# A change to a kernel

A Trainium2 kernel in Tile. Each change is traced through the code before it is run; then its result is given, and at the end why.

## The inputs

From the reference program:

~~~python
D_MODEL = 1024
BATCH = 1
SEQ = 4096
DEPTH = 1
ATTN_WIDTH = D_MODEL // 2
HGRN_WIDTH = D_MODEL - ATTN_WIDTH
MIX_WIDTH = ATTN_WIDTH + HGRN_WIDTH
ATTN_HEAD_DIM = 64
ATTN_HEADS = ATTN_WIDTH // ATTN_HEAD_DIM
HGRN_EXPAND = 128
HGRN_HEADS = HGRN_WIDTH // HGRN_EXPAND
DILATED_PATTERNS = ((128, 1), (512, 4), (2048, 16))
ATTN_BLOCK = 128
ROPE_THETA = 500000.0
ROPE_DIMS = ATTN_HEAD_DIM // 4
HGRN_CHUNK = 64
NORM_EPS = 1e-6
IN_COLS = 4 * ATTN_WIDTH + 4 * HGRN_WIDTH
kernel_name = "hymba_dilated_attn_hgrn2_hybrid"
_first_inputs = setup_inputs
_narrow_inputs = setup_inputs
_drawn_inputs = setup_inputs
def setup_inputs(seed: int = 0) -> dict:
    key = jax.random.key(seed)
    ks = jax.random.split(key, 10)
    x = jax.random.normal(ks[0], (BATCH, SEQ, D_MODEL), jnp.float32)
    offset = jax.random.randint(ks[1], (BATCH, 1), 0, 4096, dtype=jnp.int32)
    positions = (offset + jnp.arange(SEQ, dtype=jnp.int32)[None, :]).astype(jnp.int32)
    w_in = jax.random.normal(ks[2], (DEPTH, D_MODEL, IN_COLS), jnp.float32) * D_MODEL ** -0.5
    w_out = jax.random.normal(ks[3], (DEPTH, MIX_WIDTH, D_MODEL), jnp.float32) * MIX_WIDTH ** -0.5
    mix_norm_w = 1.0 + 0.02 * jax.random.normal(ks[4], (DEPTH, D_MODEL), jnp.float32)
    attn_out_norm_w = 1.0 + 0.02 * jax.random.normal(ks[5], (DEPTH, ATTN_WIDTH), jnp.float32)
    hgrn_out_norm_w = 1.0 + 0.02 * jax.random.normal(ks[6], (DEPTH, HGRN_WIDTH), jnp.float32)
    hgrn_lb_raw = 0.1 * jax.random.normal(ks[7], (DEPTH + 1, HGRN_WIDTH), jnp.float32)
    final_norm_w = 1.0 + 0.02 * jax.random.normal(ks[8], (D_MODEL,), jnp.float32)
    return {"x": x, "positions": positions, "w_in": w_in, "w_out": w_out,
            "mix_norm_w": mix_norm_w, "attn_out_norm_w": attn_out_norm_w,
            "hgrn_out_norm_w": hgrn_out_norm_w, "hgrn_lb_raw": hgrn_lb_raw,
            "final_norm_w": final_norm_w}
def setup_inputs(seed=0):
    import zlib
    import numpy as np
    out = dict(_first_inputs(seed))
    spreads = {}
    factors = {}
    for name, (base, spread) in spreads.items():
        noise = np.random.default_rng([zlib.crc32(name.encode()), seed]).standard_normal(out[name].shape)
        drawn = base * np.exp(spread * noise) if base else spread * noise
        out[name] = __import__('jax').numpy.asarray(drawn.astype(out[name].dtype))
    for name, factor in factors.items():
        out[name] = (out[name] * factor).astype(out[name].dtype)
    return out
def setup_inputs(seed=0):
    out = dict(_narrow_inputs(seed))
    wider = {'mix_norm_w': 3.6,
     'attn_out_norm_w': 8.65,
     'hgrn_out_norm_w': 8.59,
     'hgrn_lb_raw': 12.0,
     'final_norm_w': 3.37}
    for name, times in wider.items():
        mean = out[name].mean()
        out[name] = (mean + times * (out[name] - mean)).astype(out[name].dtype)
    return out
def setup_inputs(seed=0):
    import zlib
    import numpy as np
    out = dict(_drawn_inputs(seed))
    spreads = {}
    factors = {}
    for name, (base, spread) in spreads.items():
        noise = np.random.default_rng([zlib.crc32(name.encode()), seed]).standard_normal(out[name].shape)
        drawn = base * np.exp(spread * noise) if base else spread * noise
        out[name] = __import__('jax').numpy.asarray(drawn.astype(out[name].dtype))
    for name, factor in factors.items():
        out[name] = (out[name] * factor).astype(out[name].dtype)
    return out
~~~

## The kernel

This version passes the check below.

~~~python
from contextlib import ExitStack
import numpy as np
import concourse.bacc as bacc
import concourse.bass as bass
import concourse.tile as tile
from concourse import mybir
from concourse._compat import with_exitstack
from concourse.bass_utils import run_bass_kernel_spmd
F32 = mybir.dt.float32
F32R = mybir.dt.float32r
I32 = mybir.dt.int32
U8 = mybir.dt.uint8
AF = mybir.ActivationFunctionType
ALU = mybir.AluOpType
AX = mybir.AxisListType
PSUM = bass.MemoryType.PSUM
DRAM = bass.MemoryType.DRAM
S = 4096
D = 1024
NB = 32
KT = 8
NH = 8
EPS = 1e-6
NEG = -1e30
TWO_PI = 6.283185307179586
C1 = 6.28125
C2 = float(np.float32(1.9353071795e-03))
C3 = TWO_PI - C1 - C2
MAGIC = 12582912.0
BIG = 1.0e19
ORDER = ["A0", "A1", "A2", "A3", "H0", "H1", "H2", "H3"]
def cols(t, r, d, j, n, p=slice(None)):
    return t[p].rearrange("p (g r u) -> p r g u", r=d, u=8)[:, r, 16 * j : 16 * (j + n)]
@with_exitstack
def layer(ctx: ExitStack, tc: tile.TileContext, x, xT, xP, pos, w_in, w_out, nw, anw, hnw, lbraw, fnw,
          ident_in, mask_in, trih_in, invf_in, out):
    nc = tc.nc
    V, A, G, T = nc.vector, nc.scalar, nc.gpsimd, nc.tensor
    dma = nc.sync.dma_start
    const = ctx.enter_context(tc.tile_pool(name="const", bufs=1))
    dram = ctx.enter_context(tc.tile_pool(name="scratch", bufs=1, space=DRAM))
    ps_p = ctx.enter_context(tc.tile_pool(name="ps_p", bufs=2, space=PSUM))
    ps_t = ctx.enter_context(tc.tile_pool(name="ps_t", bufs=3, space=PSUM))
    ps_o = ctx.enter_context(tc.tile_pool(name="ps_o", bufs=1, space=PSUM))
    ps_h = ctx.enter_context(tc.tile_pool(name="ps_h", bufs=1, space=PSUM))
    qk_d = [dram.tile([128, 4, S], F32, name=f"qk_d{p}") for p in range(4)]
    v_d = [dram.tile([S, 2, 128], F32, name=f"v_d{p}") for p in range(4)]
    sg_d = dram.tile([S, 512], F32, name="sg_d")
    y_d = dram.tile([S, D], F32, name="y_d")
    ml_d = dram.tile([NH, 2, 2, S], F32, name="ml_d")
    omlb_d = dram.tile([1, 512], F32, name="omlb_d")
    rstd_d = dram.tile([1, S], F32, name="rstd_d")
    ident = const.tile([128, 128], F32, name="ident")
    mask = const.tile([128, 3, 256], F32, name="mask")
    trih = const.tile([128, 128], F32, name="trih")
    caus = const.tile([128, 128], U8, name="caus")
    nwt = const.tile([128, KT], F32, name="nwt")
    nnwt = const.tile([128, KT], F32, name="nnwt")
    mid = ExitStack()
    wp = mid.enter_context(tc.tile_pool(name="wp", bufs=8))
    xp = mid.enter_context(tc.tile_pool(name="xp", bufs=2))
    one = ExitStack()
    p1p = one.enter_context(tc.tile_pool(name="p1p", bufs=4))
    rcos = const.tile([128, NB, 8], F32, name="rcos")
    rsin = const.tile([128, NB, 8], F32, name="rsin")
    ssq = const.tile([128, NB], F32, name="ssq")
    rstd = const.tile([128, NB], F32, name="rstd")
    rstdn = const.tile([128, NB], F32, name="rstdn")
    dma(nwt, nw)
    V.tensor_scalar(nnwt, nwt, -1.0, None, op0=ALU.mult)
    def rotary_tables():
        su = p1p
        pt = su.tile([128, NB], I32, name="pt", bufs=1)
        pf = su.tile([128, NB], F32, name="pf", bufs=1)
        inv = su.tile([128, 8], F32, name="inv", bufs=1)
        dma(pt, pos)
        dma(inv, invf_in)
        V.tensor_copy(pf, pt)
        ang = su.tile([128, NB, 8], F32, name="ang", bufs=1)
        kk = su.tile([128, NB, 8], F32, name="kk", bufs=1)
        wrap = su.tile([128, NB, 8], F32, name="wrap", bufs=1)
        G.tensor_tensor(ang, pf.unsqueeze(2).to_broadcast([128, NB, 8]), inv.unsqueeze(1).to_broadcast([128, NB, 8]),
                        op=ALU.mult)
        G.tensor_scalar(kk, ang, 1.0 / TWO_PI, MAGIC, op0=ALU.mult, op1=ALU.add)
        G.tensor_scalar(kk, kk, MAGIC, None, op0=ALU.subtract)
        for c in (C1, C2, C3):
            V.scalar_tensor_tensor(ang, kk, -c, ang, op0=ALU.mult, op1=ALU.add)
        lim = 3.1415925
        G.tensor_scalar(kk, ang, TWO_PI / 4, None, op0=ALU.add)
        G.tensor_scalar(wrap, kk, TWO_PI / 2, -TWO_PI, op0=ALU.is_gt, op1=ALU.mult)
        G.tensor_tensor(kk, kk, wrap, op=ALU.add)
        for t in (ang, kk):
            G.tensor_scalar(t, t, lim, -lim, op0=ALU.min, op1=ALU.max)
        A.activation(rsin, ang, AF.Sin)
        A.activation(rcos, kk, AF.Sin)
    def constants():
        for t, src in ((ident, ident_in), (mask, mask_in), (trih, trih_in)):
            dma(t, src)
        V.tensor_scalar(caus, trih, 0.0, None, op0=ALU.is_gt)
    def lower_bounds():
        lb = p1p.tile([4, 2, 128], F32, name="lb", bufs=1)
        mx = p1p.tile([4, 128], F32, name="lbm", bufs=1)
        dma(lb, lbraw.rearrange("t (h e) -> h t e", h=4))
        V.tensor_max(mx, lb[:, 0], lb[:, 1])
        for t in range(2):
            V.tensor_sub(lb[:, t], lb[:, t], mx)
        A.activation(lb, lb, AF.Exp)
        V.tensor_add(mx, lb[:, 0], lb[:, 1])
        V.reciprocal(mx, mx)
        V.tensor_mul(mx, mx, lb[:, 1])
        dma(omlb_d.rearrange("o (h e) -> (o h) e", h=4), mx)
    def rsqrt(pool, u, n, scale, eps, tag):
        m = pool.tile([128, n], F32, name=tag + "m")
        V.tensor_scalar(m, u, scale, eps, op0=ALU.mult, op1=ALU.add)
        r = pool.tile([128, n], F32, name=tag + "r")
        A.activation(r, m, AF.Ln)
        A.activation(r, r, AF.Exp, scale=-0.5)
        q = pool.tile([128, n], F32, name=tag + "q")
        V.tensor_mul(q, r, r)
        V.tensor_mul(q, q, m)
        V.tensor_scalar(q, q, -0.5, 1.5, op0=ALU.mult, op1=ALU.add)
        V.tensor_mul(r, r, q)
        return r
    def after(i, j):
        tc.add_manual_dep(i.ins, j.ins.name, mybir.DependencyInfo(mybir.DependencyClass.NoSync, mybir.DependencyReason.DATA),
                          reason="order of accumulation groups in a bank")
    def fetch_w(g, k, rp, tag, bufs):
        raw = rp.tile([128, 512], F32, name=tag, bufs=bufs)
        dma(raw, w_in[g, k])
        return raw
    def load_w(g, wp, n, rp, tag, bufs, raws=()):
        for k in range(KT):
            raw = raws[k] if k < len(raws) else fetch_w(g, k, rp, tag, bufs)
            hi = wp.tile([128, 512], F32R, name="whi", bufs=n)
            lo = wp.tile([128, 512], F32R, name="wlo", bufs=n)
            if ORDER[g][0] == "H":
                parts = ((slice(0, 128), nnwt), (slice(128, 512), nwt))
            else:
                parts = ((slice(0, 512), nwt),)
            for c, s in parts:
                A.activation(hi[:, c], raw[:, c], AF.Copy, scale=s[:, k : k + 1])
                V.scalar_tensor_tensor(lo[:, c], raw[:, c], s[:, k : k + 1], hi[:, c].bitcast(F32),
                                       op0=ALU.mult, op1=ALU.subtract)
            yield hi, lo
    def load_x(b, lo_eng):
        res = []
        with tc.high_priority():
            for h in range(2):
                raw = xp.tile([128, 512], F32, name="raw", bufs=3)
                dma(raw, xT[b, :, h * 512 : (h + 1) * 512])
                hi = xp.tile([128, 512], F32R, name="xhi", bufs=4)
                lo = xp.tile([128, 512], F32R, name="xlo", bufs=4)
                A.activation(hi, raw, AF.Copy)
                lo_eng.tensor_tensor(lo, raw, hi.bitcast(F32), op=ALU.subtract)
                res.append((hi, lo))
        return res
    def project(X, W):
        ps = ps_p.tile([128, 512], F32, name="proj")
        for k in range(KT):
            hi, lo = X[k // 4]
            c = slice((k % 4) * 128, (k % 4 + 1) * 128)
            whi, wlo = W[k]
            T.matmul(ps, hi[:, c], whi, start=(k == 0), stop=False)
            T.matmul(ps, hi[:, c], wlo, start=False, stop=False)
            T.matmul(ps, lo[:, c], whi, start=False, stop=(k == KT - 1))
        return ps
    def load_pair(t):
        res = []
        with tc.high_priority():
            for q in range(4):
                raw = xp.tile([128, 512], F32, name="raw", bufs=3)
                dma(raw, xP[t, :, q * 512 : (q + 1) * 512])
                hi = xp.tile([128, 512], F32R, name="xhi", bufs=4)
                lo = xp.tile([128, 512], F32R, name="xlo", bufs=4)
                A.activation(hi, raw, AF.Copy)
                G.tensor_tensor(lo, raw, hi.bitcast(F32), op=ALU.subtract)
                res.append((hi, lo))
        return res
    def accumulate(groups):
        first = None
        for k in range(KT):
            for g, (o, pairs) in enumerate(groups):
                for n, (l, r) in enumerate(pairs(k)):
                    m = T.matmul(o, l, r, start=first is None, stop=(k == KT - 1 and g == len(groups) - 1 and n == 2))
                    if first is None:
                        first = m
                    elif k == 0 and n == 0:
                        after(m, first)
    def project_T(X, W):
        ps = ps_p.tile([128, 512], F32, name="proj")
        def pairs(c):
            def f(k):
                xs = slice(k % 2 * 256, k % 2 * 256 + 256)
                (xh, xl), (wh, wl) = X[k // 2], W[k]
                return (wh[:, c], xh[:, xs]), (wh[:, c], xl[:, xs]), (wl[:, c], xh[:, xs])
            return f
        accumulate([(ps[:, 256 * n : 256 * (n + 1)], pairs(slice(128 * n, 128 * (n + 1)))) for n in range(2)])
        return ps
    def project_N(X, W):
        ps = ps_p.tile([128, 512], F32, name="proj")
        def pairs(n):
            def f(k):
                a = k % 2 * 256 + n * 128
                xs, c = slice(a, a + 128), slice(256, 512)
                (xh, xl), (wh, wl) = X[k // 2], W[k]
                return (xh[:, xs], wh[:, c]), (xh[:, xs], wl[:, c]), (xl[:, xs], wh[:, c])
            return f
        accumulate([(ps[:, 256 * n : 256 * (n + 1)], pairs(n)) for n in range(2)])
        return ps
    def row_sums(b):
        s2 = p1p.tile([128, 2], F32, name="s2")
        for h in range(2):
            xr = xp.tile([128, 512], F32, name="raw", bufs=3)
            dma(xr, x[b * 128 : (b + 1) * 128, h * 512 : (h + 1) * 512])
            A.activation(xr, xr, AF.Square, accum_out=s2[:, h : h + 1])
        V.tensor_add(ssq[:, b : b + 1], s2[:, 0:1], s2[:, 1:2])
    def row_stats(b):
        r = rsqrt(p1p, ssq[:, b : b + 1], 1, 1.0 / D, EPS, "rs")
        V.tensor_copy(rstd[:, b : b + 1], r)
    def sigm(e):
        V.tensor_scalar(e, e, BIG, 1.0, op0=ALU.min, op1=ALU.add)
        A.activation(e, e, AF.Ln)
        A.activation(e, e, AF.Exp, scale=-1.0)
    def attn_rows(pool, p, b, ps, gv, pt_):
        bs = slice(b * 128, (b + 1) * 128)
        rt = pool.tile([128, 512], F32, name="rt")
        A.activation(rt, ps, AF.Copy, scale=rstd[:, b : b + 1])
        t2 = pool.tile([128, 4, 16], F32, name="rot")
        c = rt[:, 0:256].rearrange("p (q e) -> p q e", q=4)
        sn = rsin[:, b : b + 1, :].to_broadcast([128, 4, 8])
        V.scalar_tensor_tensor(t2[:, :, 0:8], c[:, :, 8:16], -1.0, sn, op0=ALU.mult, op1=ALU.mult)
        V.tensor_mul(t2[:, :, 8:16], c[:, :, 0:8], sn)
        c4 = c[:, :, 0:16].rearrange("p q (h e) -> p q h e", h=2)
        V.tensor_mul(c4, c4, rcos[:, b : b + 1, :].unsqueeze(1).to_broadcast([128, 4, 2, 8]))
        V.tensor_add(c[:, :, 0:16], c[:, :, 0:16], t2)
        hl = pool.tile([128, 2, 128], F32R, name="hl")
        rv = rt[:, 256:384].rearrange("p (q e) -> p q e", q=2)
        V.tensor_copy(hl[:, :, 0:64], rv)
        G.tensor_tensor(hl[:, :, 64:128], rv, hl[:, :, 0:64].bitcast(F32), op=ALU.subtract)
        dma(v_d[p][bs], hl.bitcast(F32))
        for q in range(2):
            T.transpose(pt_[:, q * 128 : (q + 1) * 128], rt[:, q * 128 : (q + 1) * 128], ident)
        st = pool.tile([128, 4, 128], F32R, name="stk")
        sf = st.rearrange("p n c -> p (n c)")
        A.activation(sf[:, 0:256], pt_, AF.Copy)
        V.tensor_sub(sf[:, 256:512], pt_, sf[:, 0:256].bitcast(F32))
        dma(qk_d[p][:, :, bs], st.bitcast(F32))
        e = pool.tile([128, 128], F32, name="sg")
        A.activation(e, rt[:, 384:512], AF.Exp, scale=-1.0)
        sigm(e)
        V.tensor_mul(e, e, rt[:, 384:512])
        V.tensor_mul(e, e, gv)
        dma(sg_d[bs, p * 128 : (p + 1) * 128], e)
    hst = {}
    def load_vec(pool, name):
        p = int(name[1])
        c = slice(p * 128, (p + 1) * 128)
        v0 = pool.tile([128, 128], F32, name="gv0" + name[0], bufs=3 if name[0] == "A" else 2)
        dma(v0, (anw if name[0] == "A" else hnw)[:, c].partition_broadcast(128))
        if name[0] == "A":
            return v0
        v1 = pool.tile([128, 2], F32, name="gv1", bufs=2)
        dma(v1[:, 0:1], omlb_d[:, c].rearrange("o c -> c o"))
        V.tensor_scalar(v1[:, 1:2], v1[:, 0:1], -1.0, None, op0=ALU.mult)
        return v0, v1
    def hgrn_gates(t, ps):
        omlb, nomlb = hvec[1][:, 0:1], hvec[1][:, 1:2]
        rb = hp.tile([128, 256], F32, name="hrb", bufs=1)
        dma(rb, rstd_d[:, t * 256 : (t + 1) * 256].partition_broadcast(128))
        z = hp.tile([128, 2, 256], F32, name="hz", bufs=1)
        e = hp.tile([128, 2, 256], F32, name="he", bufs=1)
        V.tensor_tensor(z, ps.rearrange("p (a c) -> p a c", a=2), rb.unsqueeze(1).to_broadcast([128, 2, 256]), op=ALU.mult)
        A.activation(e, z, AF.Exp, scale=-1.0)
        sigm(e)
        G.tensor_tensor(z[:, 1], z[:, 1], e[:, 1], op=ALU.mult)
        cum = hp.tile([128, 256], F32, name="hcum", bufs=1)
        A.activation(cum, e[:, 0], AF.Ln, scale=nomlb, bias=1.0)
        V.tensor_tensor_scan(cum, keep, cum, 0.0, op0=ALU.mult, op1=ALU.add)
        half = hp.tile([128, 2], F32, name="hhalf", bufs=1)
        V.tensor_scalar(half, cum[:, 127:256:128], 0.5, None, op0=ALU.mult)
        for n in range(2):
            c = slice(128 * n, 128 * (n + 1))
            V.tensor_scalar(cum[:, c], cum[:, c], half[:, n : n + 1], None, op0=ALU.subtract)
        ea = hp.tile([128, 256], F32, name="hea", bufs=2)
        A.activation(ea, cum, AF.Exp)
        A.activation(cum, cum, AF.Exp, scale=-1.0)
        qd = hp.tile([128, 256], F32, name="hqd", bufs=2)
        G.tensor_tensor(qd, z[:, 1], ea, op=ALU.mult)
        kd = hp.tile([128, 256], F32, name="hkd", bufs=2)
        V.scalar_tensor_tensor(kd, e[:, 0], omlb, cum, op0=ALU.mult, op1=ALU.mult)
        return qd, kd, ea
    def hgrn_values(t, ps):
        n0 = 2 * t % 4
        if n0 == 0:
            hst["gv"] = hp.tile([128, 4, 256], F32, name="hgv", bufs=2)
            hst["ss"] = hp.tile([128, 4], F32, name="hss", bufs=2)
        gv = hst["gv"][:, n0 : n0 + 2]
        for n in range(2):
            b = 2 * t + n
            A.activation(gv[:, n], ps[:, 256 * n : 256 * (n + 1)], AF.Copy, scale=rstdn[:, b : b + 1])
        e = hp.tile([128, 2, 128], F32, name="heg", bufs=1)
        A.activation(e, gv[:, :, 0:128], AF.Exp, scale=-1.0)
        sigm(e)
        G.tensor_tensor(gv[:, :, 0:128], gv[:, :, 0:128], e, op=ALU.mult)
        G.tensor_tensor(gv[:, :, 0:128], gv[:, :, 0:128], hvec[0].unsqueeze(1).to_broadcast([128, 2, 128]), op=ALU.mult)
    def hgrn_block(hh, b, qd, kd, g):
        st = hst
        vo = st["gv"][:, b % 4, 128:256]
        p = ps_h.tile([128, 512], F32, name=f"hp{b % 2 + 1}")
        T.matmul(p[0:64, 0:128], kd[:, 0:64], qd, start=True, stop=True)
        T.matmul(p[64:128, 64:128], kd[:, 64:128], qd[:, 64:128], start=True, stop=True)
        T.transpose(p[:, 384:512], kd, ident)
        k = hp.tile([128, 128], F32, name="hk", bufs=2)
        A.activation(k, p[:, 384:512], AF.Copy)
        att = atts[b % 2]
        V.copy_predicated(att[0:64, :], caus[0:64, :], p[0:64, 0:128])
        V.copy_predicated(att[64:128, 64:128], caus[64:128, 64:128], p[64:128, 64:128])
        kv = T.matmul(p[:, 128:256], k, vo, start=True, stop=True)
        po = p[:, 256:384]
        o1 = T.matmul(po, att, vo, start=True, stop=(b == 0))
        after(o1, kv)
        if b > 0:
            sp = hp.tile([128, 128], F32, name="hs", bufs=2)
            V.tensor_scalar(sp, st["R"], st["g"], g, op0=ALU.mult, op1=ALU.mult)
            T.matmul(po, qd, sp, start=False, stop=True)
        R = hp.tile([128, 128], F32, name="hR", bufs=2)
        if b > 0:
            V.tensor_add(R, p[:, 128:256], sp)
        else:
            V.tensor_copy(R, p[:, 128:256])
        st["R"], st["g"] = R, g
        A.activation(vo, po, AF.Copy)
        sq = hp.tile([128, 128], F32, name="hsq", bufs=1)
        A.activation(sq, vo, AF.Square, accum_out=st["ss"][:, b % 4 : b % 4 + 1])
        if b % 4 == 3:
            r = rsqrt(hp, st["ss"], 4, 1.0 / 128, EPS, "hr")
            gv = st["gv"]
            for i in range(4):
                V.scalar_tensor_tensor(gv[:, i, 128:256], gv[:, i, 128:256], r[:, i : i + 1], gv[:, i, 0:128],
                                       op0=ALU.mult, op1=ALU.mult)
            b0 = b - 3
            yv = y_d[b0 * 128 : (b0 + 4) * 128, 512 + hh * 128 : 512 + (hh + 1) * 128].rearrange("(i r u) c -> i u r c", r=16, u=8)
            for i in range(4):
                dma(yv[i], gv[:, i, 128:256])
    def load_qk(h, c0, n):
        cs = slice(c0, c0 + n)
        qk = qk_d[h // 2][64 * (h % 2) : 64 * (h % 2) + 64]
        for t, u0, u1 in ((KH, 1, 1), (KL, 3, 3), (QS, 0, 2)):
            dma(t[0:64, cs].bitcast(F32), qk[:, u0, cs])
            dma(t[64:128, cs].bitcast(F32), qk[:, u1, cs])
    def queries(d, r, j0):
        if d == 1:
            return QS[:, 128 * j0 : 128 * (j0 + 4)]
        q = tp.tile([128, 512], F32R, name="qc", bufs=2)
        if d == 16:
            v = QS.rearrange("p (g r u) -> p r g u", r=16, u=8)[:, r : r + 2]
            G.tensor_copy(q.rearrange("p (r g u) -> p r g u", r=2, u=8), v)
        else:
            G.tensor_copy(q.rearrange("p (g u) -> p g u", u=8), cols(QS, r, d, j0, 4))
        return q
    def score(h, d, r, j0, q, ml, loc):
        ps = ps_t.tile([128, 512], F32, name="att")
        pt = tp.tile([128, 512], F32, name="pt", bufs=5)
        off = 0
        parts = []
        for j in (j0, j0 + 1):
            nk = 2 if j else 1
            o = ps[:, off : off + 128 * nk]
            ks = (r, d, j - nk + 1, nk)
            T.matmul(o, q[:, j % 2 * 128 : (j % 2 + 1) * 128], cols(KH, *ks), start=True, stop=False)
            T.matmul(o, q[:, j % 2 * 128 : (j % 2 + 1) * 128], cols(KL, *ks), start=False, stop=True)
            parts.append((j, nk, o, off))
            off += 128 * nk
        for j, nk, o, off in parts:
            if d == 1:
                m, l = ml[:, 0, j, 2:3], ml[:, 1, j, 2:3]
            else:
                c = j * d + r
                m, l = ml[:, 0, c : c + 1], ml[:, 1, c : c + 1]
            p_ = pt[:, off : off + 128 * nk]
            V.tensor_tensor_reduce(out=p_, in0=o, in1=mask[:, (1, 4, 16).index(d), 256 - 128 * nk : 256], scale=-0.125, scalar=3e38,
                                   op0=ALU.add, op1=ALU.min, accum_out=m)
            A.activation(p_, p_, AF.Exp, scale=-1.0, bias=m, accum_out=l)
            for k in range(nk):
                loc[(j - nk + 1 + k, j)] = pt[:, off + 128 * k : off + 128 * (k + 1)]
    def flip(d, j0, nb, loc):
        units = [(k, q) for k in (j0, j0 + 1) for q in (k, k + 1) if q < nb]
        w = 128 * len(units)
        ps = ps_t.tile([128, 512], F32, name="att")
        for n, u in enumerate(units):
            T.transpose(ps[:, n * 128 : (n + 1) * 128], loc[u], ident)
        ph = tp.tile([128, 512], F32R, name="ph", bufs=4)
        pl = tp.tile([128, 512], F32R, name="pl", bufs=4)
        A.activation(ph[:, :w], ps[:, :w], AF.Copy)
        V.tensor_sub(pl[:, :w], ps[:, :w], ph[:, :w].bitcast(F32))
        return {u: (ph, pl, n * 128) for n, u in enumerate(units)}
    def weigh(seq, out):
        po = ps_o.tile([128, 512], F32, name="po")
        steps = [(v, pp[:, o : o + 128 * n], c, n) for (v, (ph, pl, o), c, n) in seq for pp in (ph, pl)]
        for s, (v, rh, c, n) in enumerate(steps):
            T.matmul(po[:, 128 * c : 128 * (c + n)], v, rh, start=(s == 0), stop=(s == len(steps) - 1))
        return po
    def other(po, o, c=slice(0, 512)):
        t = tp.tile([128, 512], F32, name="pot", bufs=2)
        A.activation(t[o : o + 64, c], po[64 - o : 128 - o, c], AF.Copy)
        return t[o : o + 64, c]
    def exchange(h, di, ml, nat):
        d = (16, 4)[di]
        md = ml_d[h, di]
        ps = ps_t.tile([64, 128], F32, name="att")
        T.transpose(ps, ml.rearrange("i q c -> i (q c)"), ident)
        mt = tp.tile([64, 128], F32, name="mt", tag="mr", bufs=1)
        V.tensor_copy(mt, ps)
        for q in range(2):
            if d == 16:
                mv = md[q].rearrange("(j g r u) -> j r g u", g=16, r=d, u=8)
                for j in range(2):
                    dma(mv[j], mt[32 * q + 16 * j : 32 * q + 16 * (j + 1)].rearrange("r (g u) -> r g u", u=8))
            else:
                mv = md[q].rearrange("(j g r u) -> r j g u", g=16, r=d, u=8)
                for r in range(d):
                    dma(mv[r], mt[32 * q + r : 32 * (q + 1) : d].rearrange("j (g u) -> j g u", u=8))
        mr = tp.tile([32, 2, 128], F32, name="mr", tag="mr", bufs=1)
        dma(mr, md.rearrange("q (b i) -> b q i", i=128))
        return mr
    def arrive(di, mr, nat):
        ps = ps_t.tile([128, 2, 32], F32, name="att")
        for q in range(2):
            T.transpose(ps[:, q], mr[:, q], ident[0:32, 0:32])
        V.tensor_copy(nat[:, :, :, di], ps)
    def head(h):
        p, i = h // 2, h % 2
        nat = tp.tile([128, 2, NB, 3], F32, name="nat", bufs=2)
        pend = []
        for di, d in enumerate((16, 4, 1)):
            nb = NB // d
            sv = v_d[p].rearrange("(j g r u) q c -> r j g u q c", g=16, r=d, u=8)
            ml = nat if d == 1 else tp.tile([128, 2, NB], F32, name="ml", bufs=2)
            loc = {}
            ready = []
            for r in range(d):
                loc[r] = {}
                for j in range(0, nb, 2):
                    ready.append(("s", r, j))
            flips = [(r, j, min(j + 2, nb - 2)) for r in range(d) for j in range(0, nb, 2)]
            fl, carry, grp = {}, None, []
            vh = None
            for n in range(len(ready) + 2):
                if n < len(ready):
                    _, r, j = ready[n]
                    if n % 2 == 0:
                        qc = queries(d, r, j)
                    score(h, d, r, j, qc[:, 256 * (n % 2) : 256 * (n % 2 + 1)], ml, loc[r])
                    yield 1.0
                done = n - 2
                while flips and flips[0][0] * (nb // 2) + flips[0][2] // 2 <= done:
                    r, j, _ = flips.pop(0)
                    first = (j % 4 == 0) if d != 16 else (r % 2 == 0)
                    if first:
                        vh = tp.tile([128, 4, 128], F32R, name="vh", bufs=3)
                        if d == 16:
                            for n2 in range(4):
                                dma(vh[:, n2].bitcast(F32), sv[r + n2 // 2, n2 % 2, :, :, i, :])
                        elif d == 4:
                            for n2 in range(4):
                                dma(vh[:, n2].bitcast(F32), sv[r, j + n2, :, :, i, :])
                        else:
                            dma(vh.bitcast(F32), v_d[p][j * 128 : (j + 4) * 128, i, :].rearrange("(j p) c -> p j c", p=128))
                        fl = {}
                    f = flip(d, j, nb, loc[r])
                    fl.update({(r,) + u: x for u, x in f.items()})
                    yield 1.0
                    if first:
                        continue
                    if d == 16:
                        r0 = r - 1
                        seq = [(vh[:, 2 * n2], fl[(r0 + n2, 0, 0)], 2 * n2, 2) for n2 in range(2)]
                        seq += [(vh[:, 2 * n2 + 1], fl[(r0 + n2, 1, 1)], 2 * n2 + 1, 1) for n2 in range(2)]
                        po = weigh(seq, None)
                        pv = po.rearrange("p (r g u) -> p r g u", r=2, u=8)
                        V.tensor_tensor(OA[0:64].rearrange("p (g r u) -> p r g u", r=16, u=8)[:, r0 : r0 + 2],
                                        pv[0:64], other(po, 0).rearrange("p (r g u) -> p r g u", r=2, u=8), op=ALU.add)
                        yield 1.0
                        continue
                    j0 = j - 2
                    if j0 == 0:
                        carry = None
                    seq = [(vh[:, n2], fl[(r, j0 + n2, j0 + n2)], n2, 2) for n2 in (0, 2, 1)]
                    seq.append((vh[:, 3], fl[(r, j0 + 3, j0 + 3)], 3, 1))
                    if carry is not None:
                        seq.append(carry + (0, 1))
                    po = weigh(seq, None)
                    if j0 + 4 < nb:
                        carry = (vh[:, 3], fl[(r, j0 + 3, j0 + 4)])
                    if d == 4:
                        V.tensor_tensor(cols(OA, r, 4, j0, 4, slice(64, 128)), po[64:128].rearrange("p (g u) -> p g u", u=8),
                                        other(po, 64).rearrange("p (g u) -> p g u", u=8), op=ALU.add)
                        yield 1.0
                        continue
                    g = j0 // 4
                    if g % 2 == 0:
                        o1 = tp.tile([128, 512], F32, name="o1", bufs=2)
                    c1 = slice(256 * (g % 2), 256 * (g % 2 + 1))
                    for e, c in ((0, slice(0, 256)), (64, slice(256, 512))):
                        V.tensor_tensor(o1[e : e + 64, c1], po[e : e + 64, c], other(po, e, c), op=ALU.add)
                    if h + 1 < NH and g:
                        load_qk(h + 1, 512 * (g - 1), 512)
                        if g == 7:
                            load_qk(h + 1, 512 * g, 512)
                    yield 1.0
                    if g % 2:
                        yield from finish(h, 4 * (g - 1), o1, nat)
                if di and n == 3:
                    arrive(di - 1, pend.pop(), nat)
            if d != 1:
                pend.append(exchange(h, di, ml, nat))
    def finish(h, b0, o1, nat):
        bs = slice(b0 * 128, (b0 + 8) * 128)
        sg = tp.tile([128, 8, 64], F32, name="sgt", bufs=1)
        dma(sg, sg_d[bs, 64 * h : 64 * h + 64].rearrange("(i p) c -> p i c", p=128))
        nm, ls = nat[:, 0, b0 : b0 + 8], nat[:, 1, b0 : b0 + 8]
        top = tp.tile([128, 8], F32, name="top", bufs=1)
        V.tensor_reduce(top, nm, axis=AX.X, op=ALU.min)
        wt = tp.tile([128, 8, 3], F32, name="wt", bufs=1)
        V.tensor_sub(wt, top.unsqueeze(2).to_broadcast([128, 8, 3]), nm)
        A.activation(wt, wt, AF.Exp)
        dw = tp.tile([128, 8, 3], F32, name="dw", bufs=1)
        V.tensor_mul(dw, wt, ls)
        den = tp.tile([128, 8], F32, name="den", bufs=1)
        V.reduce_sum(den, dw, axis=AX.X)
        V.tensor_mul(den, den, den)
        pr = tp.tile([128, 8, 3, 64], F32, name="pr", bufs=1)
        for u in range(4):
            ps = ps_t.tile([128, 2, 3, 64], F32, name="att")
            b = u // 2 * 4 + u % 2
            for n in range(2):
                c = slice((b0 + b + 2 * n) * 128, (b0 + b + 2 * n + 1) * 128)
                T.transpose(ps[:, n, 0:2].rearrange("p a b -> p (a b)"), OA[:, c], ident)
            T.transpose(ps[:, :, 2], o1[:, u * 128 : (u + 1) * 128], ident)
            bs2 = slice(b, b + 3, 2)
            V.tensor_tensor(pr[:, bs2], ps, wt[:, bs2].unsqueeze(3).to_broadcast([128, 2, 3, 64]), op=ALU.mult)
            yield 1.0
        num = pr[:, :, 1]
        G.tensor_tensor(num, pr[:, :, 0], num, op=ALU.add)
        G.tensor_tensor(num, num, pr[:, :, 2], op=ALU.add)
        sq = pr[:, :, 0]
        A.activation(sq, num, AF.Square)
        ss = tp.tile([128, 8], F32, name="nss", bufs=1)
        V.reduce_sum(ss, sq, axis=AX.X)
        V.scalar_tensor_tensor(ss, den, 64 * EPS, ss, op0=ALU.mult, op1=ALU.add)
        r = rsqrt(tp, ss, 8, 1.0 / 64, 0.0, "nr")
        G.tensor_tensor(num, num, r.unsqueeze(2).to_broadcast([128, 8, 64]), op=ALU.mult)
        G.tensor_tensor(num, num, sg, op=ALU.mult)
        dma(y_d[bs, 64 * h : 64 * h + 64].rearrange("(i p) c -> p i c", p=128), num)
        yield 0.5
    HEAD_COST = 48 * 2 + 24 + 4 * 4.5
    def attention():
        for c0 in range(0, S, 1024):
            load_qk(0, c0, 1024)
            yield 0.0
        for h in range(NH):
            yield from head(h)
    def take(budget):
        while budget > 0 and queue:
            c = next(queue[0], None)
            if c is None:
                queue.pop(0)
            else:
                budget -= c
        return budget
    w1 = one.enter_context(tc.tile_pool(name="w1", bufs=8))
    W4 = [[], [], []]
    for n, t in enumerate(load_w(0, wp, 8, p1p, "wraw", 4)):
        W4[0].append(t)
        if n == 0:
            X = load_x(0, G)
            rotary_tables()
    ps0 = project(X, W4[0])
    row_sums(0)
    X1 = load_x(1, V)
    raws = [fetch_w(1, k, p1p, "wraw", 4) for k in range(4)]
    constants()
    gv = [load_vec(p1p, n) for n in ORDER[:3]]
    tc.strict_bb_all_engine_barrier()
    A.preload_act_table_set("natural_log_exp_and_others")
    def rows(g, b, ps):
        attn_rows(p1p, g, b, ps, gv[g], ps_t.tile([128, 256], F32, name="att"))
    with tc.high_priority():
        row_stats(0)
    rows(0, 0, ps0)
    for g in range(3):
        if g:
            W4[g] = list(load_w(g, w1, 16, p1p, "wraw", 4, raws if g == 1 else ()))
            rows(g, 0, project(X, W4[g]))
        ps0 = project(X1, W4[g])
        if g == 0:
            row_sums(1)
            row_stats(1)
        rows(g, 1, ps0)
    X = load_x(2, G)
    for b in range(2, NB):
        row_sums(b)
        row_stats(b)
        Xn = load_x(b + 1, G) if b + 1 < NB else None
        for g in range(3):
            rows(g, b, project(X, W4[g]))
        X = Xn
        if b == 5:
            lower_bounds()
    one.close()
    two = ExitStack()
    big = two.enter_context(tc.tile_pool(name="big", bufs=1))
    tp = two.enter_context(tc.tile_pool(name="tp", bufs=2))
    QS = big.tile([128, S], F32R, name="QS")
    KH = big.tile([128, S], F32R, name="KH")
    KL = big.tile([128, S], F32R, name="KL")
    OA = big.tile([128, S], F32, name="OA")
    queue = [attention()]
    HOLD = 5
    rate = NH * HEAD_COST / (5 * NB - HOLD)
    left = 0.0
    W = list(load_w(3, wp, 8, xp, "raw", 3))
    X = load_x(0, G)
    with tc.tile_pool(name="p1b", bufs=2) as p1b:
        pr_ = ps_h.tile([128, 512], F32, name="hp1")
        T.transpose(pr_[0:32, 0:128], rstd, ident)
        rr = p1b.tile([32, 128], F32, name="rr", bufs=1)
        V.tensor_copy(rr.rearrange("b (u r) -> b r u", r=16), pr_[0:32, 0:128].rearrange("b (r u) -> b r u", u=8))
        T.transpose(pr_[:, 128:160], rr, ident[0:32, 0:32])
        V.tensor_copy(rstdn, pr_[:, 128:160])
        dma(rstd_d.rearrange("o (b p) -> (o b) p", p=128), rr)
        gv3 = load_vec(p1b, ORDER[3])
        for b in range(NB):
            Xn = load_x(b + 1, G) if b + 1 < NB else None
            attn_rows(p1b, 3, b, project(X, W), gv3, ps_h.tile([128, 256], F32, name="hp1"))
            X = Xn
            if b < 4:
                next(queue[0])
            if b >= HOLD:
                left = take(left + rate)
    three = ExitStack()
    hp = three.enter_context(tc.tile_pool(name="hp", bufs=1))
    atts = []
    for i in range(2):
        t = hp.tile([128, 128], F32, name=f"att{i}", bufs=1)
        V.memset(t, 0.0)
        atts.append(t)
    keep = hp.tile([128, 256], F32, name="keep", bufs=1)
    V.memset(keep, 1.0)
    V.memset(keep[:, 0:256:128], 0.0)
    W = list(load_w(4, wp, 8, xp, "raw", 3))
    X = load_pair(0)
    for g in range(4, 8):
        hvec = load_vec(hp, ORDER[g])
        for t in range(NB // 2):
            qd, kd, ea = hgrn_gates(t, project_T(X, W))
            hgrn_values(t, project_N(X, W))
            if (g, t) != (7, NB // 2 - 1):
                X = load_pair((t + 1) % (NB // 2))
            for n in range(2):
                c = slice(128 * n, 128 * (n + 1))
                hgrn_block(g - 4, 2 * t + n, qd[:, c], kd[:, c], ea[:, 128 * n + 127 : 128 * n + 128])
                left = take(left + rate)
        if g < 7:
            W = list(load_w(g + 1, wp, 8, xp, "raw", 3))
    def fetch_wo(n, k, rp, tag, bufs):
        raw = rp.tile([128, 512], F32, name=tag, bufs=bufs)
        dma(raw, w_out[k * 128 : (k + 1) * 128, n * 512 : (n + 1) * 512])
        return raw
    def split_wo(raw, hi, lo):
        A.activation(hi, raw, AF.Copy)
        V.tensor_sub(lo, raw, hi.bitcast(F32))
        return hi, lo
    def load_y(b):
        res = []
        for hf in range(2):
            yt = xp.tile([128, 512], F32, name="raw", bufs=3)
            dma(yt, y_d[b * 128 : (b + 1) * 128, hf * 512 : (hf + 1) * 512])
            pt_ = ps_h.tile([128, 512], F32, name=f"hp{hf + 1}")
            for k in range(4):
                c = slice(k * 128, (k + 1) * 128)
                T.transpose(pt_[:, c], yt[:, c], ident)
            hi = xp.tile([128, 512], F32R, name="xhi", bufs=4)
            lo = xp.tile([128, 512], F32R, name="xlo", bufs=4)
            A.activation(hi, pt_, AF.Copy)
            V.tensor_sub(lo, pt_, hi.bitcast(F32))
            res.append((hi, lo))
        return res
    WO = [[], []]
    for k in range(KT):
        raw = fetch_wo(0, k, xp, "raw", 3)
        WO[0].append(split_wo(raw, wp.tile([128, 512], F32R, name="whi", bufs=8), wp.tile([128, 512], F32R, name="wlo", bufs=8)))
    three.close()
    fp = two.enter_context(tc.tile_pool(name="fp", bufs=2))
    raws = [fetch_wo(1, k, fp, "woraw", 4) for k in range(4)]
    fnwt = fp.tile([128, D], F32, name="fnwt", bufs=1)
    dma(fnwt, fnw.partition_broadcast(128))
    take(10 ** 9)
    Y = [load_y(0), load_y(1)]
    ps0 = [project(Y[0], WO[0]), project(Y[1], WO[0])]
    w1hi = big.tile([128, S], F32R, name="w1hi", tag="QS")
    w1lo = big.tile([128, S], F32R, name="w1lo", tag="KH")
    xr4 = big.tile([128, S], F32, name="xr4", tag="KL")
    for k in range(KT):
        raw = raws[k] if k < 4 else fetch_wo(1, k, fp, "woraw", 4)
        c = slice(k * 512, (k + 1) * 512)
        WO[1].append(split_wo(raw, w1hi[:, c], w1lo[:, c]))
    xrs = {}
    def residual(b, n, ps):
        if b not in xrs:
            xrs[b] = xr4[:, b % 4 * D : (b % 4 + 1) * D]
            dma(xrs[b], x[b * 128 : (b + 1) * 128, :])
        cn = slice(n * 512, (n + 1) * 512)
        V.tensor_add(xrs[b][:, cn], ps, xrs[b][:, cn])
    def final_norm(b):
        xr = xrs.pop(b)
        ss = fp.tile([128, 2], F32, name="fss")
        for n in range(2):
            sq = fp.tile([128, 512], F32, name="fsq")
            A.activation(sq, xr[:, n * 512 : (n + 1) * 512], AF.Square, accum_out=ss[:, n : n + 1])
        V.tensor_add(ss[:, 0:1], ss[:, 0:1], ss[:, 1:2])
        r = rsqrt(fp, ss[:, 0:1], 1, 1.0 / D, EPS, "fr")
        V.scalar_tensor_tensor(xr, xr, r, fnwt, op0=ALU.mult, op1=ALU.mult)
        dma(out[b * 128 : (b + 1) * 128, :].rearrange("(u r) c -> r u c", r=16), xr)
    for b in range(2):
        residual(b, 0, ps0[b])
    for b in range(2):
        residual(b, 1, project(Y[b], WO[1]))
        final_norm(b)
    Yn = load_y(2)
    for b in range(2, NB):
        Yb, Yn = Yn, load_y(b + 1) if b + 1 < NB else None
        for n in range(2):
            residual(b, n, project(Yb, WO[n]))
        final_norm(b)
    two.close()
    mid.close()
def kernel(x, positions, w_in, w_out, mix_norm_w, attn_out_norm_w, hgrn_out_norm_w, hgrn_lb_raw, final_norm_w):
    f = np.float32
    xs = np.ascontiguousarray(x[0])
    xc = np.ascontiguousarray(xs.reshape(NB, 8, 16, D).transpose(0, 2, 1, 3)).reshape(S, D)
    xT = np.ascontiguousarray(xc.reshape(NB, 128, KT, 128).transpose(0, 3, 2, 1)).reshape(NB, 128, D)
    idx = []
    for name in ORDER:
        p = int(name[1])
        if name[0] == "A":
            for t in range(4):
                idx.append(np.arange(128) + 512 * t + 128 * p)
        else:
            for t in (1, 0, 3, 2):
                idx.append(np.arange(128) + 2048 + 512 * t + 128 * p)
    idx = np.concatenate(idx)
    w = np.ascontiguousarray(w_in[0][:, idx].reshape(KT, 128, 8, 512).transpose(2, 0, 1, 3))
    i = np.arange(128)
    ms = []
    for m in (16, 4, 1):
        n = m * (i // (8 * m) * 8 + i % 8) + i // 8 % m
        for lower in (False, True):
            ms.append(np.where((n[:, None] >= n[None, :]) if lower else (n[:, None] <= n[None, :]), 0.0, NEG).astype(f))
    arrays = {
        "x": xc,
        "xT": xT,
        "xP": np.ascontiguousarray(xs.reshape(NB // 2, 256, KT, 128).transpose(0, 3, 2, 1)).reshape(NB // 2, 128, 2 * D),
        "pos": np.ascontiguousarray(positions[0].reshape(NB, 8, 16).transpose(2, 1, 0).reshape(128, NB)),
        "w_in": w,
        "w_out": np.ascontiguousarray(w_out[0]),
        "nw": np.ascontiguousarray(mix_norm_w[0].reshape(KT, 128).T),
        "anw": np.ascontiguousarray(attn_out_norm_w[0].reshape(1, 512)),
        "hnw": np.ascontiguousarray(hgrn_out_norm_w[0].reshape(1, 512)),
        "lbraw": np.ascontiguousarray(hgrn_lb_raw),
        "fnw": np.ascontiguousarray(final_norm_w.reshape(1, D)),
        "ident_in": np.eye(128, dtype=f),
        "mask_in": np.concatenate(ms, axis=1).reshape(128, 3, 256),
        "trih_in": ((i[:, None] <= i[None, :]) - 0.5).astype(f),
        "invf_in": np.tile((f(500000.0) ** (-np.arange(8, dtype=f) * f(0.125))).astype(f), (128, 1)),
    }
    nc = bacc.Bacc("TRN2", target_bir_lowering=False, num_devices=1)
    args = [nc.dram_tensor(n, a.shape, mybir.dt.from_np(a.dtype), kind="ExternalInput").ap() for n, a in arrays.items()]
    o = nc.dram_tensor("out", (S, D), F32, kind="ExternalOutput").ap()
    with tile.TileContext(nc, schedule_with_timeline_sim=True) as tc:
        layer(tc, *args, o)
    r = run_bass_kernel_spmd(nc, [arrays], core_ids=[0])
    return r.results[0]["out"].reshape(1, S, D)
~~~

## The check

Each version is built for the chip and then run in the instruction-level simulator with its race detector on. The run must end, and the outputs must be finite and agree with the reference within bounds. A version can fail by a data race, a semaphore race, a deadlock, NaN or inf, wrong values, a read of memory that it has not written, or a refusal by the build. The simulator fills memory that was never written with NaN and refuses most reads of bytes that still belong to an earlier tile. Tile gives a tile its slot at its first write; tiles of one tag take their slots in the order in which the code first writes them, while other ready work may be reordered; a deadlock over slots is found when the kernel is built. The race detector takes semaphore waits and drains, with what follows from them, as order. Queue order serves between TensorE's matmuls and transposes, except in the row-tile case below; on another engine it does not order a compute instruction's write after an earlier compute instruction's read, whatever the distance. It also counts as data races, when nothing orders them, two engines on one PSUM bank and 32-partition quadrant, reads included; two matmuls from different row tiles of one tiling mode into one bank and quadrant; and two Pool instructions in which different Q7 cores both read or both write the same 16 partitions, the cores being counted from each operand's start partition. A wait on an engine's compute instruction covers its earlier compute instructions. Most reads of SBUF or PSUM bytes last written under another tensor's name are refused, padding included.

## Change 1, to the kernel above

~~~diff
--- before.py
+++ after.py
@@ -276,11 +276,8 @@
         cum = hp.tile([128, 256], F32, name="hcum", bufs=1)
         A.activation(cum, e[:, 0], AF.Ln, scale=nomlb, bias=1.0)
         V.tensor_tensor_scan(cum, keep, cum, 0.0, op0=ALU.mult, op1=ALU.add)
-        half = hp.tile([128, 2], F32, name="hhalf", bufs=1)
-        V.tensor_scalar(half, cum[:, 127:256:128], 0.5, None, op0=ALU.mult)
-        for n in range(2):
-            c = slice(128 * n, 128 * (n + 1))
-            V.tensor_scalar(cum[:, c], cum[:, c], half[:, n : n + 1], None, op0=ALU.subtract)
+        c2 = cum.rearrange("p (n c) -> p n c", n=2)
+        V.scalar_tensor_tensor(c2, c2[:, :, 127:128].to_broadcast([128, 2, 128]), -0.5, c2, op0=ALU.mult, op1=ALU.add)
         ea = hp.tile([128, 256], F32, name="hea", bufs=2)
         A.activation(ea, cum, AF.Exp)
         A.activation(cum, cum, AF.Exp, scale=-1.0)
@@ -313,8 +310,7 @@
         k = hp.tile([128, 128], F32, name="hk", bufs=2)
         A.activation(k, p[:, 384:512], AF.Copy)
         att = atts[b % 2]
-        V.copy_predicated(att[0:64, :], caus[0:64, :], p[0:64, 0:128])
-        V.copy_predicated(att[64:128, 64:128], caus[64:128, 64:128], p[64:128, 64:128])
+        V.copy_predicated(att, caus, p[:, 0:128])
         kv = T.matmul(p[:, 128:256], k, vo, start=True, stop=True)
         po = p[:, 256:384]
         o1 = T.matmul(po, att, vo, start=True, stop=(b == 0))
~~~

### Trace

1. The diff, hunk by hunk.
 - Hunk 1, `hgrn_gates`: the tag `hhalf` and three Vector instructions go. One in-place `V.scalar_tensor_tensor` on `cum` (SBUF, [128,256] F32, viewed [128,2,128]) takes their place, with a zero-step operand at columns 127 and 255.
 - Hunk 2, `hgrn_block`: two `copy_predicated` calls, on partitions 0-63 columns 0-127 and on partitions 64-127 columns 64-127, become one over `att` [128,128], `caus` [128,128] and `p[:, 0:128]` in the PSUM tile `hp1` or `hp2`.

2. Hunk 1, arithmetic. Before: `half` = 0.5·cum[127] and 0.5·cum[255], subtracted from each half. Now the result is (last · -0.5) + c2. For n=0, column 0 gives cum[0] - 0.5·cum[127]; column 127 gives half of itself; column 128 uses cum[255]; column 255 gives half of itself. The numbers agree with the old ones.

3. Hunk 1, overlap: does the output overwrite column 127 while it is still needed as the broadcast operand? Columns 0 to 126 are written before 127, and column 127 of block 0 is last used by its own element; block 1 then reads column 255, which is written last. The Trainium skill's Vector engine page gives 2x_2P to single-source ops only, because the second port carries the other tensor; with two fp32 tensor inputs there is no split into halves. Ascending order holds and the overlap is harmless.

4. Hunk 1, operands. All three are SBUF F32, start at partition 0 and cover 128 partitions, so the two inputs start in one quadrant. Shapes are [128,2,128] on each side. `cum` was fully written by `V.tensor_tensor_scan`, and Tile sees the read after write through `cum`. `A.activation(ea, cum, AF.Exp)` follows under the same name. Nothing else reads `hhalf`. This hunk closes.

5. Hunk 2, who writes `p[:, 0:128]`? The lines are
 `T.matmul(p[0:64, 0:128], kd[:, 0:64], qd, start=True, stop=True)` and
 `T.matmul(p[64:128, 64:128], kd[:, 64:128], qd[:, 64:128], start=True, stop=True)`.
 The first covers partitions 0-63, columns 0-127; the second covers partitions 64-127, columns 64-127. `T.transpose(p[:, 384:512], kd, ident)` covers columns 384-511. The later matmuls fill 128-255 and 256-383. The rectangle of partitions 64-127, columns 0-63 has no writer in this tile. `start=True` clears has_written bits, not data, by the PSUM page of the Trainium skill, so it does not count as a write either.

6. What do those bytes hold? For b=0 the tag is `f"hp{b % 2 + 1}"` = hp1, with bufs=1. Its earlier tile is the [128,256] passed to `attn_rows` from the fourth attention pass; there `T.transpose(pt_[:, q * 128 : (q + 1) * 128], ...)` fills columns 0-255 on all partitions. So the rectangle holds data of an earlier tile of that slot. For b=1 the tag is hp2, first used in this loop; the rectangle was never written at all unless another tile had that bank, and none of the code gives it one before. For b=2 the slot returns to hp1 and the rectangle is again unwritten by its new tile; b=31 likewise with hp2.

7. Does the mask spare the read? `trih_in` is `(i[:, None] <= i[None, :]) - 0.5`; for row 64..127 and column 0..63 it is -0.5, so `caus` is 0 and `att` there would keep its memset 0.0. The value result would therefore be right, and no NaN would be selected. Yet the data operand's access pattern names the rectangle, and the engine streams it regardless of the predicate. The check refuses most reads of bytes that still belong to an earlier tile, and of bytes never written. The old pair of calls stayed within the written regions; the merged one does not.

8. Remaining places in hunk 2. `caus` is U8 and fully written in `constants()`; `att` is fully written by `V.memset(t, 0.0)`. Only one tensor-valued operand is in PSUM. The ACT copy of columns 384-511 and this Vector read share the bank, but Tile orders same-bank accesses of two engines. No deadlock arises: no tile is added and one tag is dropped.

9. Weighing. Hunk 1 is sound in value, order and legality. Hunk 2 reads partitions 64-127, columns 0-63 of `p`, which no instruction of this tile writes, on every block and every schedule, first at g=4, b=0, where bytes of the previous `hp1` tile lie. The forecast is a refused read of unwritten or stale PSUM. The one thing that could spare it is a simulator that checks only the predicated-in elements, which would leave the values correct.

Verdict before the run: it reads memory that it has not written, or goes out of bounds (chance of passing: 8 in 100).

### Result

The version read memory that it had not written, or went out of bounds.

~~~text
RuntimeError: Attempt to read data for psum tensor hp1_10835 (id: 457) accessed memory that's potentially conflicting with
  - hp1_10469 (line 631, id: 447)
~~~

## Trying a fix

Steps 5 to 7 found this. The refused tensor hp1_10835 is the `p` read by the merged `copy_predicated`, and hp1_10469 (line 631) is an earlier `hp1` tile. The rectangle p[64:128, 0:64] needs a finite writer, which one more matmul supplies while keeping the merged copy.

~~~diff
--- before.py
+++ after.py
@@ -306,4 +306,5 @@
         p = ps_h.tile([128, 512], F32, name=f"hp{b % 2 + 1}")
         T.matmul(p[0:64, 0:128], kd[:, 0:64], qd, start=True, stop=True)
+        T.matmul(p[64:128, 0:64], kd[:, 0:64], qd[:, 0:64], start=True, stop=True)
         T.matmul(p[64:128, 64:128], kd[:, 64:128], qd[:, 64:128], start=True, stop=True)
         T.transpose(p[:, 384:512], kd, ident)
~~~

Three matmuls now write all of `p[:, 0:128]`. The new one repeats products already formed on partitions 0-63, so it adds no overflow, as the true far-corner product might; `caus` is 0 there. Its `start=True` cannot split the `po` group, since `o1` waits for `att`. It adds no tile, and all matmuls here use the same rows. The risk left is a fault in hunk 1 that the refusal hid, which looks small. Chance of passing: 90 in 100.

The patched version passed the check.

The run confirms that a written rectangle lets the merged `copy_predicated` pass; the patched version was not run on a chip. The patch gives the refused read a writer and keeps the merged Vector call. Its price is one added matmul in every block. As `caus` masks out its products, `att` gets the same values with or without it, so by the code the patch only quiets the check. The extra order is only what the read needs. Hunk 1 passed along with it but was not tested alone, and no other printed place shows the slip.

## Why change 1 failed

The rule is in the check: most reads of bytes that still belong to an earlier tile, or that were never written, are refused; the merged `copy_predicated` read was refused, whatever the predicate selects. Before the change, two narrower `copy_predicated` calls kept each read inside the part that its own matmul had written.

On a chip, likely only the checker objects: `caus` is 0 throughout the rectangle, so by the code the stale values are never selected and `att` keeps its memset zeros. Not run on a chip.

The trace in hindsight. The forecast was right. Step 5 decided it by setting the two written rectangles against the merged read, and step 6 found the bytes of an earlier `hp1` tile, which fits the message. Step 7's claim that the engine reads the rectangle "regardless of the predicate" rested on no quoted rule; the message bears it out for the simulator only. The doubt in step 9, a simulator that checks only the selected elements, is settled against that reading. The in-place `scalar_tensor_tensor` of hunk 1, closed in steps 2 to 4, is also in the patched version, which passed.

To carry over. When masked reads of a partly written tile are merged into one wider read, check that this tile writes every byte of the wider rectangle first: the predicate does not excuse the read in this check.
